# A change to a kernel

A Trainium2 kernel in raw Bass. Each change is traced through the code before it is run; then its result is given, and at the end why.

## The inputs

From the reference program:

~~~python
D_MODEL = 1024
BATCH = 1
SEQ = 256
DEPTH = 2
EPS = 1e-6
A_HEADS = 8
A_DHEAD = 64
A_QK = A_HEADS * 2 * A_DHEAD
A_V = A_HEADS * 2 * A_DHEAD
Q_BLOCK = 128
M_HEADS = 8
M_DQK = 64
M_DV = 128
M_QK = M_HEADS * M_DQK
M_V = M_HEADS * M_DV
CONV_K = 4
CHUNK = 64
F_BIAS_OFFSET = 3.0
D_FF = 2816
FFN_SCALE = 0.5
SPLIT_SIZES = [A_QK, A_QK, A_V, M_QK, M_QK, M_V, M_V, M_HEADS, M_HEADS, 2 * D_MODEL]
SPLIT_IDX = [int(v) for v in np.cumsum(SPLIT_SIZES)[:-1]]
C_IN = int(sum(SPLIT_SIZES))
HEAD_DIM = 64
D_MIX = D_MODEL
GROUP_W = D_MIX // 4
N_HEADS_A = GROUP_W // HEAD_DIM
N_HEADS_B = GROUP_W // HEAD_DIM
N_GROUPS_C = 4
N_GROUPS_D = 4
MOBA_BLOCK = 256
MOBA_TOPK = 3
QBLOCK = 128
ROPE_THETA = 500000.0
ROPE_DIM = HEAD_DIM // 4
SGU_CHUNK = 128
POOL_WINDOWS = (2, 4, 8, 16)
CONV_WIDTH = 3
DN_ALPHA = (2 * DEPTH) ** 0.25
DN_BETA = (8 * DEPTH) ** -0.25
LN_EPS = 1e-5
IN_SPLITS = tuple(int(s) for s in np.cumsum(IN_SIZES)[:-1])
N_IN = int(sum(IN_SIZES))
def setup_inputs(seed=0):
    out = dict(first_inputs(seed))
    for name, value in second_inputs(seed + 1).items():
        if name != "x":
            out[name + "_2"] = value
    return out
def setup_inputs(seed=0):
    import zlib
    import numpy as np
    out = dict(_drawn_inputs(seed))
    spreads = {}
    factors = {'attn_lam_q2': 3.079,
     'conv_b': 2.716,
     'igate_b': 64.0,
     'gate_b': 8.0,
     'b_forget_2': 64.0,
     'sgu_ln_g_2': 8.0,
     'sgu_ln_b_2': 28.806,
     'sgu_b_2': 3.456,
     'pool_scale_2': 2.921,
     'conv_b_2': 6.679}
    for name, (base, spread) in spreads.items():
        noise = np.random.default_rng([zlib.crc32(name.encode()), seed]).standard_normal(out[name].shape)
        drawn = base * np.exp(spread * noise) if base else spread * noise
        out[name] = __import__('jax').numpy.asarray(drawn.astype(out[name].dtype))
    for name, factor in factors.items():
        out[name] = (out[name] * factor).astype(out[name].dtype)
    return out
~~~

## The kernel

This version passes the check below. Parts that the changes do not touch are left out, as marked.

~~~python
# ... lines 1 to 4 stand in the diff
F32R = mybir.dt.float32r
ALU = mybir.AluOpType
ACT = mybir.ActivationFunctionType
AX = mybir.AxisListType
P = 128
T = 256
QT = T // P
D = 1024
KT = D // P
FF = 2816
NF = FF // P
DEPTH = 2
# ... lines 17 to 19 left out
A_SCALE = 64 ** -0.5
HEADS = 8
NEG = -1e30
RING = 4
AHEAD = RING - 1
DOWN_PARTS = -(-NF // KT)
G_UP = 2 * NF // RING
# ... lines 27 to 30 left out
G_MIX2 = 7
G_L2 = G_MIX2 + G_FFN
# ... lines 33 to 40 stand in the diff
    _at += _n
# ... lines 42 to 61 stand in the diff
            size = 4
            for n in shape[1:]:
                size *= n
            here = place[0] if at is None else at
            if at is None:
                place[0] += (size + 63) // 64 * 64
            return nc.alloc_sbuf_tensor_at(name, shape, dt, offset=here), here + (size + 63) // 64 * 64
        def sem(name):
            return ctx.enter_context(nc.semaphore(name))
        w_raw, _ = sb("w_raw", [P, RING, KT * P])
        w_hi, _ = sb("w_hi", [P, RING, KT * P], F32R)
        w_lo, _ = sb("w_lo", [P, RING, KT * P], F32R)
        xr, _ = sb("x_residual", [P, KT, T])
        y, _ = sb("y", [P, KT, T])
        h32, _ = sb("h32", [P, KT, T])
# ... lines 77 to 82 stand in the diff
        rs, _ = sb("rstd", [P, T])
# ... lines 84 to 94 stand in the diff
        act32, _ = sb("act32", [P, 2, T])
        act_hi, _ = sb("act_hi", [P, NF, T], F32R)
        act_lo, _ = sb("act_lo", [P, NF, T], F32R)
        end_ffn = place[0]
        place[0] = region
        qk, _ = sb("qk", [P, 2 * HEADS, T])
        yms_hi, _ = sb("ym_hi", [P, KT, T], F32R, at=region)
        yms_lo, _ = sb("ym_lo", [P, KT, T], F32R, at=region + KT * T * 4)
        v_tok, _ = sb("v_tok", [P, HEADS, QT, P])
        shared2 = place[0]
        mv_tok, _ = sb("mv_tok", [P, HEADS, QT, P])
        gl, _ = sb("gates_merge", [P, 16, T])
        ya_hi, _ = sb("ya_hi", [P, KT, T], F32R)
        ya_lo, _ = sb("ya_lo", [P, KT, T], F32R)
        vT, _ = sb("vT", [P, 2, T])
        sm, _ = sb("scores", [P, 2, 3 * P])
        nmx, _ = sb("neg_max", [P, 4])
        den, _ = sb("row_sums", [P, 4])
        rden, _ = sb("row_scales", [P, 4])
        mx, _ = sb("row_max", [P, 4])
        ya32, _ = sb("ya32", [P, T])
        shared_heads = place[0]
        comb, _ = sb("combined", [P, 3 * P])
        aT, _ = sb("attn_T", [P, 3 * P])
        osq, _ = sb("o_squares", [P, T])
        o_rs, _ = sb("o_rstd", [P, T])
        zw, _ = sb("decay", [P, 3 * P])
        mp, _ = sb("mlstm_p", [P, 3 * P])
        mden, _ = sb("mlstm_den", [P, T])
        mrec, _ = sb("mlstm_rec", [P, T])
        hn, _ = sb("mlstm_h", [P, T])
        heads_end = place[0]
        row_i, _ = sb("row_i", [HEADS, T])
        row_abs, _ = sb("row_abs", [HEADS, T])
        row_l1, _ = sb("row_l1", [HEADS, T])
        row_min, _ = sb("row_min", [HEADS, T])
        scan_f, _ = sb("scan_f", [HEADS, 2, P + T])
        scan_m, _ = sb("scan_m", [HEADS, 2, P + T])
        neg_m, _ = sb("row_neg_m", [HEADS, T])
        row_fm, _ = sb("row_fm", [HEADS, T])
        row_e, _ = sb("row_e", [HEADS, T])
        gT, _ = sb("g_tok", [P, QT, HEADS])
        end_mix = place[0]
        place[0] = shared_heads
        gv, _ = sb("gelu_v", [P, 2, T])
        gu, _ = sb("gelu_u", [P, 2 * T])
        c32, _ = sb("c32", [P, 2 * T])
        r8, _ = sb("sgu_rstd", [P, 8])
        m8, _ = sb("sgu_mean", [P, 8])
        v8, _ = sb("sgu_var", [P, 8])
        assert place[0] <= heads_end
        place[0] = shared2
        aT8, _ = sb("attn_T8", [P, 8, 3 * P])
        xc, _ = sb("sgu_centred", [P, 2 * T])
        sqc, _ = sb("sgu_squares", [P, 2 * T])
        vn, _ = sb("sgu_normed", [P, 2 * T])
        pooled, _ = sb("pooled", [P, 2, T])
        end_mix2 = place[0]
        PAD = 16
        pda, _ = sb("pool_a", [P, 2, PAD + T], at=region + 8 * T * 4)
        pdb, _ = sb("pool_b", [P, 2, PAD + T], at=region + 8 * T * 4 + 2176 + 64)
        d32, _ = sb("d32", [P, 2, T], at=region + 8 * T * 4 + 2 * (2176 + 64))
        place[0] = max(end_ffn, end_mix, end_mix2)
        assert place[0] <= nc.sbuf_usable_end, (place[0], nc.sbuf_usable_end)
        ident = cst[:, CC["ident"]:CC["ident"] + P]
        ones_model = cst[:, CC["ones_model"]:CC["ones_model"] + P]
        ones_head = cst[:, CC["ones_head"]:CC["ones_head"] + P]
        ones = cst[:, CC["ones"]:CC["ones"] + P]
        mask_rows = cst[:, CC["mask_rows"]:CC["mask_rows"] + 3 * P]
        mask_cols = cst[:, CC["mask_cols"]:CC["mask_cols"] + P]
        def p1(name, k=0, n=1):
# ... lines 166 to 171 stand in the diff
        o_tile = [bk[:, 0:T] for bk in bank]
        tr = bank[3]
        raw_full = [sem(f"raw_full{s}") for s in range(RING)]
        hi_ready = sem("hi_ready")
# ... lines 176 to 186 stand in the diff
        rstd_ready = sem("rstd_ready")
        h_ready = sem("h_ready")
# ... lines 189 to 200 stand in the diff
        vt_ready = sem("vt_ready")
        vt_stored = sem("vt_stored")
# ... lines 203 to 292 left out
        def ahead(g, s):
            return (g, s + AHEAD) if s + AHEAD < RING else (g + 1, s + AHEAD - RING)
        U_Q, U_K, U_V, U_MQK, U_MO, U_MV, U_GL, U_PA, U_PM, U_OUT = 0, 8, 16, 24, 32, 40, 48, 64, 72, 80
        A0 = 17
        M0 = A0 + 3 * HEADS + 1
# ... lines 298 to 312 stand in the diff
                        sp.wait_ge(split_done, RING * (g0 + i) + s + 1)
                        sp.dma_start(w_raw[:, s], src(RING * i + s)).then_inc(raw_full[s], 16)
            def rows(w, first):
                return lambda u: w[bass.ds(first + u, 1)].rearrange("a p n -> (a p) n")
            def ffn(g0, w_up, w_down, f):
# ... lines 318 to 332 left out
            sp.dma_start(out, xr[:]).then_inc(stored, 16)
            sp.wait_ge(stored, 16)
        @block.scalar
        def _(act):
            def exp_set():
                nc.scalar.preload_act_table_set("natural_log_exp_and_others")
            def hi_split(g, s, first=False):
                act.wait_ge(raw_full[s], 16 * (g + 1))
# ... lines 341 to 354 stand in the diff
                nb = (l * 3 + i) * KT
                for m in range(KT):
                    act.wait_ge(h_ready, nb + m + 1)
                    nc.scalar.activation(h_hi[:, m], h32[:, m], ACT.Copy).then_inc(hi_act, 1)
            def y_tile(yb, m, b, w, slot):
                nc.scalar.activation(y[:, bass.ds(m, 1)].rearrange("p a t -> p (a t)"), o_tile[b],
                                     ACT.Identity, scale=w)
                act.wait_ge(acc_ready, yb * (KT + 1) + m)
                nc.scalar.activation(y_sqr[:, slot], o_tile[b], ACT.Square).then_inc(y_sq, 1)
# ... lines 364 to 378 stand in the diff
                with act.Fori(0, 2) as i:
                    for mm in range(4):
                        for part in range(DOWN_PARTS):
                            q = DOWN_PARTS * mm + part
# ... lines 383 to 390 stand in the diff
                act.wait_ge(lam_sum, l + 1)
                nc.scalar.activation(lame[:], side[1][:, 0:2], ACT.Exp).then_inc(lam_exp, 1)
                def attn_exp(h):
                    act.wait_ge(nmax_ready, l * HEADS + h + 1)
                    for k, (m, qt) in enumerate(((0, 0), (0, 1), (1, 0), (1, 1))):
                        s = sm[:, m, 0:P] if qt == 0 else sm[:, m, P:3 * P]
                        i = nc.scalar.activation(s, s, ACT.Exp, bias=nmx[:, 2 * m + qt:2 * m + qt + 1],
                                                 scale=A_SCALE, accum_out=den[:, 2 * m + qt:2 * m + qt + 1])
# ... lines 399 to 409 left out
                def gates():
                    act.wait_ge(gates_raw, l + 1)
                    nc.scalar.activation(row_i[:], side[2][0:HEADS, 0:T], ACT.Identity,
                                         bias=p1("igate_b")[0:HEADS]).then_inc(gate_act, 1)
                    nc.scalar.activation(row_abs[:], side[2][32:32 + HEADS, 0:T], ACT.Abs,
                                         bias=p1("fgate_b")[32:32 + HEADS]).then_inc(gate_act, 1)
# ... lines 416 to 457 left out
                for i in range(G_MIX * RING):
# ... lines 459 to 495 left out
                    if U_PM <= i < U_OUT:
                        m = i - U_PM
                        act.wait_ge(proj_done, l * 24 + 8 + 2 * (m + 1))
                        nc.scalar.activation(h_hi[:, m], gl[:, m], ACT.Copy).then_inc(hi_act, 1)
                    if i >= U_OUT:
                        act.wait_ge(unit_done, g0 * RING + i + 1)
# ... lines 502 to 507 stand in the diff
                    act.wait_ge(centred, e * KT + m + 1)
                    nc.scalar.activation(h32[:, m], y[:, m], ACT.Square).then_inc(sq_ready, 1)
                act.wait_ge(stat_ready, E0 + 2 + 2 * e)
                nc.scalar.activation(lnv[:], side[1][:, 0:T], ACT.Ln, bias=eps2[:]).then_inc(lnv_ready, 1)
                act.wait_ge(lnv_ready, E0 + 1 + e)
# ... lines 513 to 520 stand in the diff
                with act.Fori(0, G_UP) as i:
                    g = g0 + i
                    for p in range(2):
                        act.wait_ge(gated, f * NF + i * 2 + p + 1)
                        for half in range(2):
                            s = 2 * p + half
                            hi_split(*ahead(g, s))
                            act.wait_ge(unit_done, g * RING + s + 1)
                            w = par[:, bass.ds(i * 2 + (C2["conv_w"] + 2 * 2 * NF + half * NF + p), 1)]
                            b = par[:, bass.ds(i * 2 + (C2["conv_b"] + half * NF + p), 1)]
                            nc.scalar.activation(cbuf[:, s], o_tile[s], ACT.Identity, scale=w,
                                                 bias=b).then_inc(conv2_base, 1)
# ... lines 533 to 539 left out
            def mixer2(l, g0):
                n28 = l * 18
                def forget():
                    act.wait_ge(f_raw, l + 1)
                    nc.scalar.activation(row_abs[0:4], side[1][0:4, 0:T], ACT.Abs,
                                         bias=p2("b_forget")[0:4]).then_inc(f_act, 1)
# ... lines 546 to 594 left out
                for i in range(G_MIX2 * RING):
# ... lines 596 to 612 left out
                    if i == V_OUT:
# ... lines 614 to 632 stand in the diff
                g = l * G_L2 + G_B2
# ... lines 634 to 636 left out
        def _(dve):
            def lo_split(g, s):
                dve.wait_ge(hi_ready, g * RING + s + 1)
                nc.vector.tensor_tensor(w_lo[:, s], w_raw[:, s], w_hi[:, s].bitcast(F32),
                                        ALU.subtract).then_inc(split_done, 1)
            def pre_norm(l, i, w):
                dve.wait_ge(rstd_ready, l * 6 + 2 * i + 1)
                hb = (l * 4 + (0, 1, 3)[i]) * KT
                nb = (l * 3 + i) * KT
                def rest(m):
                    dve.wait_ge(hi_act, hb + m + 1)
                    nc.vector.tensor_tensor(h_lo[:, m], h32[:, m], h_hi[:, m].bitcast(F32),
                                            ALU.subtract).then_inc(h_split, 1)
                for m in range(KT):
                    nc.vector.scalar_tensor_tensor(out=h32[:, m], in0=xr[:, m], scalar=p1(w, m), in1=rs[:],
                                                   op0=ALU.mult, op1=ALU.mult).then_inc(h_ready, 1)
                    if m > 0:
                        rest(m - 1)
                rest(KT - 1)
            def clear_acc(yb):
                nc.vector.memset(acc[:], 0.0).then_inc(acc_ready, 1)
            def add_squares(yb, m, slot):
# ... lines 659 to 689 stand in the diff
                with dve.Fori(0, 2) as i:
                    for mm in range(4):
                        for part in range(DOWN_PARTS):
# ... lines 693 to 699 stand in the diff
                nc.vector.tensor_tensor(lamp[:, 0:1], p1("lam", 0), p1("lam", 1), ALU.mult)
                nc.vector.tensor_tensor(lamp[:, 1:2], p1("lam", 2), p1("lam", 3), ALU.mult)
                nc.vector.tensor_tensor(wn[:], p1("attn_norm"), p1("one_minus_lam_init"),
                                        ALU.mult).then_inc(lam_step, 1)
                dve.wait_ge(lam_exp, l + 1)
                nc.vector.scalar_tensor_tensor(out=nlam[:, 0:1], in0=lame[:, 1:2], scalar=lame[:, 0:1],
                                               in1=p1("lam_init"), op0=ALU.subtract,
                                               op1=ALU.subtract).then_inc(lam_ready, 1)
# ... lines 708 to 840 left out
                for i in range(G_MIX * RING):
# ... lines 842 to 874 left out
                    if i == U_OUT:
# ... lines 876 to 882 stand in the diff
                                               op1=ALU.add).then_inc(z_ready, 1)
                dve.wait_ge(z_ready, l * (2 * KT) + (i * KT + 5) + m)
                dve.wait_ge(acc_ready, (l * 2 + i) * (KT + 1) + (Y0 + 1) + m)
                nc.vector.tensor_tensor(acc[:], acc[:], z, ALU.add).then_inc(acc_ready, 1)
            def layer_norm(l, i, g):
                e = l * 2 + i
                dve.wait_ge(stat_ready, E0 + 1 + 2 * e)
                for m in range(KT):
                    nc.vector.tensor_tensor(y[:, m], xr[:, m], stat, ALU.subtract).then_inc(centred, 1)
                dve.wait_ge(rstd_ready, E0 + 1 + e)
                def rest(m):
                    dve.wait_ge(hi_act, H0 + KT + e * KT + m + 1)
# ... lines 895 to 901 stand in the diff
                rest(KT - 2)
                rest(KT - 1)
            def conv_ffn(l, g0):
                f = l + 4
                with dve.Fori(0, G_UP) as i:
                    g = g0 + i
                    for p in range(2):
# ... lines 909 to 922 left out
                        dve.wait_ge(act_split, f * NF + i * 2 + p + 1)
                        dve.wait_ge(conv2_done, l * (2 * NF) + i * 4 + 2 * p + 6)
# ... lines 925 to 930 stand in the diff
                        for part in range(DOWN_PARTS):
                            q = DOWN_PARTS * mm + part
                            lo_split(*ahead(g0 + G_UP + i * DOWN_PARTS + q // RING, q % RING))
                        dve.wait_ge(unit_done, (g0 + G_UP + i * DOWN_PARTS) * RING + DOWN_PARTS * (mm + 1))
                        add_residual(l, 1, i * 4 + mm, o_tile[mm])
                layer_norm(l, 1, "ln2_g")
            def mixer2(l, g0):
# ... lines 938 to 1022 left out
                for i in range(G_MIX2 * RING):
# ... lines 1024 to 1049 left out
                    if i >= V_OUT:
                        dve.wait_ge(unit_done, g0 * RING + i + 1)
                        add_residual(l, 0, i - V_OUT, o_tile[i % 3])
# ... lines 1053 to 1087 stand in the diff
                nc.gpsimd.tensor_tensor(hi, src, ones_t, ALU.mult).then_inc(rounded, 1)
                pool.wait_ge(rounded, n)
                nc.gpsimd.tensor_tensor(lo, src, hi.bitcast(F32), ALU.subtract).then_inc(done, 1)
# ... lines 1091 to 1093 left out
            def ffn(l, w):
                f = l * 2 + w
                with pool.Fori(0, G_UP) as i:
                    for p in range(2):
                        pool.wait_ge(gated, f * NF + i * 2 + p + 3)
                        j = i * 2 + p
# ... lines 1100 to 1105 stand in the diff
                                        ones[0:HEADS].unsqueeze(1).to_broadcast([HEADS, 2, P]), ALU.subtract)
# ... lines 1107 to 1111 left out
                for h in range(HEADS):
                    pool.wait_ge(mw_ready, n8 + h + 1)
                    nc.gpsimd.tensor_tensor(zw[:, 0:P], zw[:, 0:P], mask_cols, ALU.mult).then_inc(mwm_ready, 1)
                    nc.gpsimd.tensor_tensor(zw[:, T:], zw[:, T:], mask_cols, ALU.mult).then_inc(mwm_ready, 1)
# ... lines 1116 to 1121 stand in the diff
                      n8 * 2 + HEADS + h + 1, ym_split)
            def conv_ffn(l):
                f = l + 4
                with pool.Fori(0, G_UP) as i:
                    for p in range(2):
                        pool.wait_ge(gated, f * NF + i * 2 + p + 3)
# ... lines 1128 to 1131 left out
            def mixer2(l):
# ... lines 1133 to 1174 left out
                          cd_rounded, l * 4 + ct + 1, cd_split)
                pool.wait_ge(d_ready, l + 1)
# ... lines 1177 to 1183 stand in the diff
                    .then_inc(par_in, 16)
                ffn(l, 0)
                pool.wait_ge(consts_in, 16)
                pool.wait_ge(unit_done, (l * G_L1 + G_FFN) * RING)
# ... lines 1188 to 1199 left out
        def _(pe):
            def product(dst, s, k, hi, lo, first, last):
                w = slice(k * P, (k + 1) * P)
                nc.tensor.matmul(dst, w_hi[:, s, w], hi, start=first, stop=False)
                nc.tensor.matmul(dst, w_hi[:, s, w], lo, start=False, stop=False)
                return nc.tensor.matmul(dst, w_lo[:, s, w], hi, start=False, stop=last)
            def unit(g, s):
                pe.wait_ge(split_done, g * RING + (s + 1 + RING))
            def model_unit(dst, s, hi, lo, waits=None):
                for k in range(KT):
                    if waits:
                        waits(k)
                    r = product(dst, s, k, hi[:, k], lo[:, k], k == 0, k == KT - 1)
                r.then_inc(unit_done, 1)
            def pre_norm(l, i):
                for m in range(KT):
                    pe.wait_ge(sq_ready, (l * 3 + i) * KT + m + 1)
                    r = nc.tensor.matmul(stat, ones_model, h32[:, m], start=(m == 0), stop=(m == KT - 1))
                r.then_inc(stat_ready, 1)
            def post_norm(yb):
                pe.wait_ge(acc_ready, yb * (KT + 1) + KT + 1)
                nc.tensor.matmul(stat, ones_model, acc[:], start=True, stop=True).then_inc(stat_ready, 1)
# ... lines 1222 to 1240 stand in the diff
                            unit(g0 + G_UP + i * DOWN_PARTS + q // RING, s)
                            ks = range(KT * part, min(KT * (part + 1), NF))
                            pe.wait_ge(act_split, f * NF + ks[-1] + 3)
# ... lines 1244 to 1246 left out
                            r.then_inc(unit_done, 1)
                post_norm(yb)
            def mixer(l, g0):
                pre_norm(l, 1)
                n8 = l * HEADS
                hb = (l * 4 + 1) * KT
# ... lines 1253 to 1433 left out
            def mixer2(l, g0):
# ... lines 1435 to 1525 left out
                for i in range(G_MIX2 * RING):
# ... lines 1527 to 1559 left out
                    else:
# ... lines 1561 to 1565 left out
                        for n, k in enumerate(K_OUT):
                            if i == V_OUT:
                                pe.wait_ge(cd_split if k >= 4 else ab_split, l * 4 + k % 4 + 1)
# ... lines 1569 to 1579 stand in the diff
                pe.wait_ge(par_in, l * 16 + 16 * (DEPTH + 1))
# ... lines 1581 to 1583 left out
def cols(a):
    import numpy as np
    return np.ascontiguousarray(a.reshape(-1, P).T)
# ... lines 1587 to 1623 left out
def pack1(v, l):
    import math
    import numpy as np
# ... lines 1627 to 1635 stand in the diff
    put("lam_init", np.full((P, 1), lam_init, np.float32))
    put("one_minus_lam_init", np.full((P, 1), 1.0 - lam_init, np.float32))
    put("conv_w", cols(v["conv_w"][l]))
# ... lines 1639 to 1643 left out
    w = np.zeros((P, KT, 2, 32), np.float32)
# ... lines 1645 to 1650 stand in the diff
    q, k, va, mqk, mv, mo, gl = (w[:, a:b] for a, b in ((0, 1024), (1024, 2048), (2048, 3072), (3072, 4096),
                                                        (4096, 5120), (5120, 6144), (6160, 8208)))
    return np.concatenate([tiles(a) for a in (q, k, va, mqk, mo, mv, gl, v["w_proj_a"][l], v["w_proj_m"][l],
# ... lines 1654 to 1664 left out
def pack2(v, l):
    import numpy as np
# ... lines 1667 to 1674 stand in the diff
    w[:, :, 0:4] = v["w_in_2"][l][:, 1536:1540].reshape(KT, P, 4).transpose(1, 0, 2)
# ... lines 1676 to 1686 left out
def mix2(v, l):
    import numpy as np
    w = v["w_in_2"][l]
# ... lines 1690 to 1696 stand in the diff
    both = range(DEPTH)
# ... lines 1698 to 1703 stand in the diff
        "w_down1": np.concatenate([down_units(b) for _, b in ffns]),
        "w_mix1": np.concatenate([mix1(v, l) for l in both]),
        "w_mix2": np.concatenate([mix2(v, l) for l in both]),
# ... lines 1707 to 1720 left out
~~~

## The check

Each version is built for the chip and then run in the instruction-level simulator with its race detector on. The run must end, and the outputs must be finite and agree with the reference within bounds. A version can fail by a data race, a semaphore race, a deadlock, NaN or inf, wrong values, a read of memory that it has not written, or a refusal by the build. The simulator fills memory that was never written with NaN and refuses most reads of bytes that still belong to an earlier tile. The race detector takes semaphore waits and drains, with what follows from them, as order. Queue order serves between TensorE's matmuls and transposes, except in the row-tile case below; on another engine it does not order a compute instruction's write after an earlier compute instruction's read, whatever the distance. It also counts as data races, when nothing orders them, two engines on one PSUM bank and 32-partition quadrant, reads included; two matmuls from different row tiles of one tiling mode into one bank and quadrant; and two Pool instructions in which different Q7 cores both read or both write the same 16 partitions, the cores being counted from each operand's start partition. A wait on an engine's compute instruction covers its earlier compute instructions. Most reads of SBUF or PSUM bytes last written under another tensor's name are refused, padding included.

## Change 1, to the kernel above

~~~diff
--- before.py
+++ after.py
@@ -1,4 +1,5 @@
 import concourse.bass as bass
+import math
 from concourse import mybir
 from contextlib import ExitStack
 F32 = mybir.dt.float32
@@ -33,8 +34,7 @@
 G_B2 = DEPTH * G_L1
 C1 = {}
 _at = 0
-for _name, _n in (("ffn1_pre", KT), ("ffn1_post", KT), ("mix_pre", KT), ("mix_post", KT), ("ffn2_pre", KT),
-                  ("ffn2_post", KT), ("attn_norm", 1), ("one_minus_lam_init", 1), ("lam_init", 1),
+for _name, _n in (("mix_pre", KT), ("mix_post", KT), ("attn_norm", 1), ("one_minus_lam_init", 1), ("lam_init", 1),
                   ("mlstm_norm", HEADS), ("conv_w", 32), ("conv_b", 8), ("gate_b", 16), ("lam", 4),
                   ("igate_b", 1), ("fgate_b", 1), ("w_gates", KT * 64)):
     C1[_name] = _at
@@ -42,20 +42,27 @@
 N1 = _at
 C2 = {}
 _at = 0
-for _name, _n in (("ln1_g", KT), ("ln1_b", KT), ("ln2_g", KT), ("ln2_b", KT), ("conv_w", 3 * 2 * NF),
+for _name, _n in (("conv_w", 3 * 2 * NF),
                   ("conv_b", 2 * NF), ("pool_scale", 2), ("b_forget", 1), ("w_forget", KT * 32),
                   ("sgu_w", 4 * P), ("pool_w", 2 * P), ("sgu_g", T), ("sgu_b_ln", T), ("sgu_b", P)):
     C2[_name] = _at
     _at += _n
 N2 = _at
+GAINS1 = ("ffn1_pre", "ffn1_post", "ffn2_pre", "ffn2_post")
+GAINS2 = ("ln1_g", "ln1_b", "ln2_g", "ln2_b")
+G_ONE = DEPTH * len(GAINS1) * KT
+G_SECOND = G_ONE + KT
+NG = G_SECOND + DEPTH * len(GAINS2) * KT
+X_DVE = 5
+X_POOL = KT - X_DVE
 CC = {}
 _at = 0
-for _name, _n in (("ident", P), ("ones_model", P), ("ones_head", P), ("ones", P), ("mask_rows", 3 * P),
+for _name, _n in (("ones_model", P), ("ones", P), ("ident", P), ("ones_head", P), ("mask_rows", 3 * P),
                   ("mask_cols", P), ("rot_cos", T), ("rot_sin", T), ("rot_swap", P), ("inv_count", 2 * T)):
     CC[_name] = _at
     _at += _n
 NC = _at
-def build(nc, x, consts, params1, params2, w_up1, w_down1, w_mix1, w_mix2, w_up2, w_down2, out):
+def build(nc, x, consts, gains, params1, params2, w_up1, w_down1, w_mix1, w_mix2, w_up2, w_down2, out):
     with ExitStack() as ctx:
         place = [(nc.sbuf_base + 63) // 64 * 64]
         def sb(name, shape, dt=F32, at=None):
@@ -77,6 +84,7 @@
         h_hi, _ = sb("h_hi", [P, KT, T], F32R)
         h_lo, _ = sb("h_lo", [P, KT, T], F32R)
         cst, _ = sb("constants", [P, NC])
+        gn, _ = sb("gains", [P, NG])
         par, _ = sb("params", [P, max(N1, N2)])
         acc, _ = sb("acc_squares", [P, T])
         y_sqr, _ = sb("y_squares", [P, 2, T])
@@ -84,11 +92,12 @@
         lnv, _ = sb("ln_variance", [P, T])
         eps1, _ = sb("eps1", [P, 1])
         eps2, _ = sb("eps2", [P, 1])
+        ln_half, _ = sb("ln_half", [P, 1])
         wn, _ = sb("attn_norm_scaled", [P, 1])
         lamp, _ = sb("lam_products", [P, 2])
         lame, _ = sb("lam_exp", [P, 2])
         nlam, _ = sb("neg_lam", [P, 2])
-        spare, _ = sb("credits", [P, 16])
+        spare, _ = sb("credits", [P, 32])
         region = place[0]
         silu_g, _ = sb("silu_g", [P, 2, T])
         cbuf, _ = sb("conv_tiles", [P, RING, T])
@@ -166,6 +175,10 @@
             return par[:, C1[name] + k:C1[name] + k + n]
         def p2(name, k=0, n=1):
             return par[:, C2[name] + k:C2[name] + k + n]
+        def g1(l, name, m):
+            return gn[:, bass.ds(l * (len(GAINS1) * KT) + m + GAINS1.index(name) * KT, 1)]
+        def g2(l, name, m):
+            return gn[:, bass.ds(l * (len(GAINS2) * KT) + m + (G_SECOND + GAINS2.index(name) * KT), 1)]
         bank = [ctx.enter_context(nc.psum_tensor(f"stream{i}", [P, 512], F32)) for i in range(4)]
         side = [ctx.enter_context(nc.psum_tensor(f"side{i}", [P, 512], F32)) for i in range(4)]
         stat = side[0][:, 0:T]
@@ -176,11 +189,14 @@
         split_done = sem("split_done")
         unit_done = sem("unit_done")
         consts_in = sem("consts_in")
-        x_in = sem("x_in")
+        ones_in = sem("ones_in")
+        gains_in = sem("gains_in")
+        x_in = [sem(f"x_in{q}") for q in range(4)]
         par_in = sem("par_in")
         par_free = sem("par_free")
         init = sem("init")
         x_ready = sem("x_ready")
+        x_pool = sem("x_pool")
         sq_ready = sem("sq_ready")
         stat_ready = sem("stat_ready")
         lnv_ready = sem("lnv_ready")
@@ -189,12 +205,15 @@
         hi_act = sem("hi_act")
         h_split = sem("h_split")
         silu_done = sem("silu_done")
+        gate_scaled = sem("gate_scaled")
+        up_scaled = sem("up_scaled")
         gated = sem("gated")
         act_rounded = sem("act_rounded")
         act_split = sem("act_split")
         y_sq = sem("y_sq")
         acc_ready = sem("acc_ready")
         y_scaled = sem("y_scaled")
+        y_pool = sem("y_pool")
         mix_evict = sem("mix_evict")
         conv_step = sem("conv_step")
         conv_done = sem("conv_done")
@@ -298,15 +317,17 @@
         V_CV, V_CU, V_DP, V_AQ, V_AK, V_BQ, V_BK, V_AV, V_BV, V_NONE, V_OUT = 0, 2, 4, 6, 8, 10, 12, 14, 16, 18, 20
         S2 = V_BQ
         H0 = 4 * DEPTH * KT
-        X0 = KT * (1 + 3 * DEPTH)
-        Q0 = 3 * DEPTH * KT
+        X0 = X_DVE * (1 + 3 * DEPTH)
+        Q0 = (3 * DEPTH + 1) * KT
         E0 = 6 * DEPTH
         Y0 = 3 * DEPTH * (KT + 1)
         K_OUT = (4, 5, 6, 7, 0, 1, 2, 3)
         @block.sync
         def _(sp):
-            sp.dma_start(cst[:], consts).then_inc(consts_in, 16)
-            sp.dma_start(xr[:], x).then_inc(x_in, 16)
+            sp.dma_start(gn[:], gains).then_inc(gains_in, 16)
+            for q in range(4):
+                sp.dma_start(xr[:, 2 * q:2 * q + 2], x[:, 2 * q:2 * q + 2]).then_inc(x_in[q], 16)
+            sp.dma_start(cst[:, 0:2 * P], consts[:, 0:2 * P]).then_inc(ones_in, 16)
             def stream(g0, groups, src):
                 with sp.Fori(0, groups) as i:
                     for s in range(RING):
@@ -341,14 +362,26 @@
                 if not first:
                     act.wait_ge(unit_done, RING * g + (s - AHEAD))
                 nc.scalar.activation(w_hi[:, s], w_raw[:, s], ACT.Copy).then_inc(hi_ready, 1)
-            def rstd(e, eps, dst, src):
+            def rstd(e, eps, dst, src, ln_scale=None):
                 act.wait_ge(stat_ready, e + 1)
                 nc.scalar.activation(lnv[:], src, ACT.Ln, bias=eps).then_inc(lnv_ready, 1)
                 act.wait_ge(lnv_ready, e + 1)
-                nc.scalar.activation(dst, lnv[:], ACT.Exp, scale=-0.5).then_inc(rstd_ready, 1)
+                nc.scalar.activation(dst, lnv[:], ACT.Exp, scale=-0.5,
+                                     bias=ln_scale if ln_scale is not None else 0.0).then_inc(rstd_ready, 1)
+            def x_tile(n, m):
+                if m < X_DVE:
+                    act.wait_ge(x_ready, n * X_DVE + m + 1)
+                else:
+                    act.wait_ge(x_pool, n * X_POOL + m - X_DVE + 1)
+            def raw_operand(l, w, wait_x):
+                for m in range(KT):
+                    wait_x(m)
+                    nc.scalar.activation(h_hi[:, m], xr[:, m], ACT.Identity,
+                                         scale=g1(l, f"ffn{w + 1}_pre", m)).then_inc(hi_act, 1)
+                    nc.scalar.activation(h32[:, m], xr[:, m], ACT.Square).then_inc(sq_ready, 1)
             def pre_norm(l, i):
                 for m in range(KT):
-                    act.wait_ge(x_ready, (l * 3 + i) * KT + m + 1)
+                    x_tile(l * 3 + i, m)
                     nc.scalar.activation(h32[:, m], xr[:, m], ACT.Square).then_inc(sq_ready, 1)
                 rstd(l * 6 + 2 * i, eps1[:], rs[:], stat)
                 hb = (l * 4 + (0, 1, 3)[i]) * KT
@@ -364,15 +397,15 @@
             def ffn(l, w, g0):
                 i_sub = 2 * w
                 f = l * 2 + w
-                pre_norm(l, i_sub)
+                rstd(l * 6 + 2 * i_sub, eps1[:], rs[:], stat)
                 nc.scalar.preload_act_table_set("silu_and_others")
                 with act.Fori(0, G_UP) as i:
                     g = g0 + i
                     for p in range(2):
                         hi_split(*ahead(g, 2 * p))
                         act.wait_ge(gated, f * NF + i * 2 + p + 1)
-                        act.wait_ge(unit_done, g * RING + 2 * p + 1)
-                        nc.scalar.activation(silu_g[:, p], o_tile[2 * p], ACT.Silu).then_inc(silu_done, 1)
+                        act.wait_ge(gate_scaled, f * NF + i * 2 + p + 3)
+                        nc.scalar.activation(silu_g[:, p], cbuf[:, p], ACT.Silu).then_inc(silu_done, 1)
                         hi_split(*ahead(g, 2 * p + 1))
                 exp_set()
                 yb = l * 3 + i_sub
@@ -383,8 +416,8 @@
                             hi_split(*ahead(g0 + G_UP + i * DOWN_PARTS + q // RING, q % RING))
                         act.wait_ge(unit_done, (g0 + G_UP + i * DOWN_PARTS) * RING + DOWN_PARTS * (mm + 1))
                         m = i * 4 + mm
-                        y_tile(yb, m, mm, par[:, bass.ds(m + C1[f"ffn{w + 1}_post"], 1)], mm % 2)
-                rstd(l * 6 + 2 * i_sub + 1, eps1[:], rs[:], stat)
+                        y_tile(yb, m, mm, g1(l, f"ffn{w + 1}_post", m), mm % 2)
+                rstd(l * 6 + 2 * i_sub + 1, eps1[:], rs[:], stat, ln_half[:])
             def mixer(l, g0):
                 pre_norm(l, 1)
                 n64 = l * 64
@@ -502,6 +535,7 @@
                         m = i - U_OUT
                         y_tile(l * 3 + 1, m, i % 3, p1("mix_post", m), m % 2)
                 rstd(l * 6 + 3, eps1[:], rs[:], stat)
+                raw_operand(l, 1, lambda m: x_tile(l * 3 + 2, m))
             def layer_norm(l, i, g, b):
                 e = l * 2 + i
                 for m in range(KT):
@@ -513,8 +547,8 @@
                 nc.scalar.activation(rs[:], lnv[:], ACT.Exp, scale=-0.5).then_inc(rstd_ready, 1)
                 for m in range(KT):
                     act.wait_ge(scaled2, e * KT + m + 1)
-                    nc.scalar.activation(xr[:, m], y[:, m], ACT.Identity, bias=p2(b, m)).then_inc(x_ready, 1)
-                    nc.scalar.activation(h_hi[:, m], y[:, m], ACT.Identity, bias=p2(b, m)).then_inc(hi_act, 1)
+                    nc.scalar.activation(xr[:, m], y[:, m], ACT.Identity, bias=g2(l, b, m)).then_inc(x_ready, 1)
+                    nc.scalar.activation(h_hi[:, m], y[:, m], ACT.Identity, bias=g2(l, b, m)).then_inc(hi_act, 1)
             def conv_ffn(l, g0):
                 f = l + 4
                 nc.scalar.preload_act_table_set("silu_and_others")
@@ -614,19 +648,19 @@
                         value_hi(2)
                         value_hi(3)
                 layer_norm(l, 0, "ln1_g", "ln1_b")
-            act.wait_ge(init, 2)
+            exp_set()
+            act.wait_ge(init, 3)
+            act.wait_ge(gains_in, 16)
+            raw_operand(0, 0, lambda m: act.wait_ge(x_in[m // 2], 16))
             for s in range(AHEAD):
                 hi_split(0, s, first=True)
             with act.Fori(0, DEPTH) as l:
-                exp_set()
-                act.wait_ge(par_in, l * 16 + 16)
                 g = l * G_L1
                 ffn(l, 0, g)
+                act.wait_ge(par_in, l * 16 + 16)
                 mixer(l, g + G_FFN)
                 ffn(l, 1, g + G_FFN + G_MIX)
-            for m in range(KT):
-                act.wait_ge(x_ready, X0 - KT + m + 1)
-                nc.scalar.activation(h_hi[:, m], xr[:, m], ACT.Copy).then_inc(hi_act, 1)
+                raw_operand(l + 1, 0, lambda m: x_tile(l * 3 + 3, m))
             with act.Fori(0, DEPTH) as l:
                 nc.scalar.preload_act_table_set("gelu_and_others")
                 act.wait_ge(par_in, l * 16 + 16 * (DEPTH + 1))
@@ -659,31 +693,49 @@
                 dve.wait_ge(y_sq, yb * KT + m + 5)
                 dve.wait_ge(acc_ready, yb * (KT + 1) + m + 1)
                 nc.vector.tensor_tensor(acc[:], acc[:], y_sqr[:, slot], ALU.add).then_inc(acc_ready, 1)
-            def post_norm(l, i, scale):
+            def post_norm(l, i, rest=None):
                 dve.wait_ge(rstd_ready, l * 6 + 2 * i + 2)
-                yb = (l * 3 + i) * KT
+                yb = (l * 3 + i) * X_DVE
                 def update(m):
                     dve.wait_ge(y_scaled, yb + m + 1)
-                    nc.vector.scalar_tensor_tensor(out=xr[:, m], in0=y[:, m], scalar=scale, in1=xr[:, m],
-                                                   op0=ALU.mult, op1=ALU.add).then_inc(x_ready, 1)
-                for m in range(KT):
+                    nc.vector.tensor_tensor(xr[:, m], y[:, m], xr[:, m], ALU.add).then_inc(x_ready, 1)
+                for m in range(X_DVE):
                     nc.vector.tensor_tensor(y[:, m], y[:, m], rs[:], ALU.mult).then_inc(y_scaled, 1)
                     if m > 0:
                         update(m - 1)
-                update(KT - 1)
+                    if rest and m > 1:
+                        rest(m - 2)
+                update(X_DVE - 1)
+                if rest:
+                    for m in range(X_DVE - 2, KT):
+                        rest(m)
+            def raw_rest(l, w, hb):
+                def rest(m):
+                    dve.wait_ge(hi_act, hb + m + 1)
+                    nc.vector.scalar_tensor_tensor(out=h_lo[:, m], in0=xr[:, m], scalar=g1(l, f"ffn{w + 1}_pre", m),
+                                                   in1=h_hi[:, m].bitcast(F32), op0=ALU.mult,
+                                                   op1=ALU.subtract).then_inc(h_split, 1)
+                return rest
             def ffn(l, w, g0):
                 i_sub = 2 * w
                 f = l * 2 + w
-                pre_norm(l, i_sub, f"ffn{w + 1}_pre")
+                dve.wait_ge(rstd_ready, l * 6 + 2 * i_sub + 1)
                 with dve.Fori(0, G_UP) as i:
                     g = g0 + i
                     for p in range(2):
+                        n = f * NF + i * 2 + p
                         lo_split(*ahead(g, 2 * p))
+                        dve.wait_ge(silu_done, n + 1)
+                        dve.wait_ge(unit_done, g * RING + 2 * p + 1)
+                        nc.vector.tensor_tensor(cbuf[:, p], o_tile[2 * p], rs[:], ALU.mult).then_inc(gate_scaled, 1)
                         lo_split(*ahead(g, 2 * p + 1))
-                        dve.wait_ge(act_split, f * NF + i * 2 + p + 1)
-                        dve.wait_ge(silu_done, f * NF + i * 2 + p + 3)
                         dve.wait_ge(unit_done, g * RING + 2 * p + 2)
-                        nc.vector.tensor_tensor(act32[:, p], silu_g[:, p], o_tile[2 * p + 1],
+                        nc.vector.tensor_tensor(cbuf[:, 2 + p], o_tile[2 * p + 1], rs[:],
+                                                ALU.mult).then_inc(up_scaled, 1)
+                        dve.wait_ge(act_split, n + 1)
+                        dve.wait_ge(silu_done, n + 3)
+                        dve.wait_ge(up_scaled, n + 3)
+                        nc.vector.tensor_tensor(act32[:, p], silu_g[:, p], cbuf[:, 2 + p],
                                                 ALU.mult).then_inc(gated, 1)
                 yb = l * 3 + i_sub
                 clear_acc(yb)
@@ -693,7 +745,7 @@
                             q = DOWN_PARTS * mm + part
                             lo_split(*ahead(g0 + G_UP + i * DOWN_PARTS + q // RING, q % RING))
                         add_squares(yb, i * 4 + mm, mm % 2)
-                post_norm(l, i_sub, 0.5)
+                post_norm(l, i_sub, raw_rest(l + 1, 0, (l * 4 + 4) * KT) if w else None)
             def mixer(l, g0):
                 pre_norm(l, 1, "mix_pre")
                 n8 = l * HEADS
@@ -876,7 +928,7 @@
                         clear_acc(l * 3 + 1)
                     if i >= U_OUT:
                         add_squares(l * 3 + 1, i - U_OUT, (i - U_OUT) % 2)
-                post_norm(l, 1, 1.0)
+                post_norm(l, 1, raw_rest(l, 1, (l * 4 + 3) * KT))
             def add_residual(l, i, m, b):
                 z = xr[:, bass.ds(m, 1)].rearrange("p a t -> p (a t)")
                 nc.vector.scalar_tensor_tensor(out=z, in0=z, scalar=ALPHA, in1=b, op0=ALU.mult,
@@ -895,7 +947,7 @@
                     nc.vector.tensor_tensor(h_lo[:, m], xr[:, m], h_hi[:, m].bitcast(F32),
                                             ALU.subtract).then_inc(h_split, 1)
                 for m in range(KT):
-                    nc.vector.scalar_tensor_tensor(out=y[:, m], in0=y[:, m], scalar=p2(g, m), in1=rs[:],
+                    nc.vector.scalar_tensor_tensor(out=y[:, m], in0=y[:, m], scalar=g2(l, g, m), in1=rs[:],
                                                    op0=ALU.mult, op1=ALU.mult).then_inc(scaled2, 1)
                     if m > 1:
                         rest(m - 2)
@@ -925,6 +977,7 @@
                         dve.wait_ge(silu_done, f * NF + i * 2 + p + 3)
                         nc.vector.tensor_tensor(act32[:, p], silu_g[:, p], cbuf[:, 2 * p + 1],
                                                 ALU.mult).then_inc(gated, 1)
+                nc.vector.memset(spare[:, 10:11], 0.0).then_inc(par_free, 1)
                 nc.vector.memset(acc[:], 0.0).then_inc(acc_ready, 1)
                 with dve.Fori(0, 2) as i:
                     for mm in range(4):
@@ -1053,35 +1106,35 @@
                 layer_norm(l, 0, "ln1_g")
             nc.vector.memset(eps1[:], EPS).then_inc(init, 1)
             nc.vector.memset(eps2[:], LN_EPS).then_inc(init, 1)
+            nc.vector.memset(ln_half[:], math.log(0.5)).then_inc(init, 1)
             nc.vector.memset(spare[:, 15:16], 0.0).then_inc(par_free, 1)
             nc.vector.memset(spare[:, 8:9], 0.0).then_inc(y_sq, 4)
             nc.vector.memset(spare[:, 11:12], 0.0).then_inc(z_ready, 4)
             nc.vector.memset(spare[:, 12:13], 0.0).then_inc(conv2_done, 4)
-            dve.wait_ge(x_in, 16)
-            nc.vector.memset(spare[:, 9:10], 0.0).then_inc(x_ready, KT)
+            dve.wait_ge(gains_in, 16)
+            rest = raw_rest(0, 0, 0)
+            for m in range(KT):
+                dve.wait_ge(x_in[m // 2], 16)
+                rest(m)
+            nc.vector.memset(spare[:, 9:10], 0.0).then_inc(x_ready, X_DVE)
             for s in range(AHEAD):
                 lo_split(0, s)
             with dve.Fori(0, DEPTH) as l:
-                dve.wait_ge(par_in, l * 16 + 16)
                 g = l * G_L1
                 ffn(l, 0, g)
+                dve.wait_ge(par_in, l * 16 + 16)
                 mixer(l, g + G_FFN)
+                nc.vector.memset(spare[:, 10:11], 0.0).then_inc(par_free, 1)
                 ffn(l, 1, g + G_FFN + G_MIX)
-                nc.vector.memset(spare[:, 10:11], 0.0).then_inc(par_free, 1)
-            for m in range(KT):
-                dve.wait_ge(hi_act, H0 + m + 1)
-                nc.vector.tensor_tensor(h_lo[:, m], xr[:, m], h_hi[:, m].bitcast(F32),
-                                        ALU.subtract).then_inc(h_split, 1)
             with dve.Fori(0, DEPTH) as l:
                 dve.wait_ge(par_in, l * 16 + 16 * (DEPTH + 1))
                 g = l * G_L2 + G_B2
                 mixer2(l, g)
                 conv_ffn(l, g + G_MIX2)
-                dve.wait_ge(x_ready, X0 + (l + 1) * (2 * KT))
-                nc.vector.memset(spare[:, 10:11], 0.0).then_inc(par_free, 1)
         @block.gpsimd
         def _(pool):
-            credits = ((split_done, RING), (silu_done, 2), (gated, 2), (act_split, 2), (vt_ready, 2), (vt_stored, 1))
+            credits = ((split_done, RING), (silu_done, 2), (gated, 2), (act_split, 2), (vt_ready, 2), (vt_stored, 1),
+                       (gate_scaled, 2), (up_scaled, 2))
             for k, (s, n) in enumerate(credits):
                 nc.gpsimd.memset(spare[:, k:k + 1], 0.0).then_inc(s, n)
             def split(src, hi, lo, rounded, n, done):
@@ -1100,6 +1153,14 @@
                         hi = act_hi[:, bass.ds(j, 1)].rearrange("p a (b t) -> p (a b) t", b=2)
                         lo = act_lo[:, bass.ds(j, 1)].rearrange("p a (b t) -> p (a b) t", b=2)
                         split(halves(act32[:, p]), hi, lo, act_rounded, f * NF + j + 1, act_split)
+                post_norm(l, 2 * w)
+            def post_norm(l, i):
+                pool.wait_ge(rstd_ready, l * 6 + 2 * i + 2)
+                for k, m in enumerate(range(X_DVE, KT)):
+                    n = (l * 3 + i) * X_POOL + k + 1
+                    nc.gpsimd.tensor_tensor(y[:, m], y[:, m], rs[:], ALU.mult).then_inc(y_pool, 1)
+                    pool.wait_ge(y_pool, n)
+                    nc.gpsimd.tensor_tensor(xr[:, m], y[:, m], xr[:, m], ALU.add).then_inc(x_pool, 1)
             def mixer(l):
                 n8 = l * HEADS
                 nc.gpsimd.tensor_tensor(scan_f[:, :, 0:P], ones[0:HEADS].unsqueeze(1).to_broadcast([HEADS, 2, P]),
@@ -1116,6 +1177,7 @@
                     if h > 0:
                         ym(n8, h - 1)
                 ym(n8, HEADS - 1)
+                post_norm(l, 1)
             def ym(n8, h):
                 pool.wait_ge(ym_ready, n8 + h + 1)
                 split(halves(ya32[:]), halves(yms_hi[:, h]), halves(yms_lo[:, h]), side_rounded,
@@ -1177,7 +1239,11 @@
                 for ct in range(2):
                     split(halves(d32[:, ct]), halves(ya_hi[:, 6 + ct]), halves(ya_lo[:, 6 + ct]),
                           cd_rounded, l * 4 + ct + 3, cd_split)
-            pool.wait_ge(consts_in, 16)
+            pool.wait_ge(x_in[3], 16)
+            nc.gpsimd.memset(spare[:, 16:17], 0.0).then_inc(x_pool, X_POOL)
+            pool.wait_ge(raw_full[AHEAD - 1], 16)
+            pool.dma_start(cst[:, 2 * P:], consts[:, 2 * P:]).then_inc(consts_in, 16)
+            pool.wait_ge(ones_in, 16)
             with pool.Fori(0, DEPTH) as l:
                 pool.wait_ge(par_free, l + 1)
                 pool.dma_start(par[:, 0:N1], params1[bass.ds(l, 1)].rearrange("a p n -> (a p) n")) \
@@ -1222,19 +1288,34 @@
             def ffn(l, w, g0):
                 i_sub = 2 * w
                 f = l * 2 + w
-                pre_norm(l, i_sub)
                 hb = (l * 4 + 3 * w) * KT
-                with pe.Fori(0, G_UP) as i:
+                def squares(k):
+                    pe.wait_ge(sq_ready, (l * 3 + i_sub) * KT + k + 1)
+                    r = nc.tensor.matmul(stat, ones_model, h32[:, k], start=(k == 0), stop=(k == KT - 1))
+                    if k == KT - 1:
+                        r.then_inc(stat_ready, 1)
+                def up_group(i, first=False):
                     for s in range(RING):
                         unit(g0 + i, s)
-                        pe.wait_ge(gated if s % 2 else silu_done, f * NF + i * 2 + s // 2 + 1)
-                        model_unit(o_tile[s], s, h_hi, h_lo,
-                                   (lambda k: pe.wait_ge(h_split, hb + k + 1)) if s == 0 else None)
+                        pe.wait_ge(up_scaled if s % 2 else gate_scaled, f * NF + i * 2 + s // 2 + 1)
+                        if first and s == 0:
+                            for k in range(KT):
+                                pe.wait_ge(h_split, hb + k + 1)
+                                r = product(o_tile[s], s, k, h_hi[:, k], h_lo[:, k], k == 0, k == KT - 1)
+                                if k < KT - 1:
+                                    squares(k)
+                            r.then_inc(unit_done, 1)
+                            squares(KT - 1)
+                        else:
+                            model_unit(o_tile[s], s, h_hi, h_lo)
+                up_group(0, first=True)
+                with pe.Fori(1, G_UP) as i:
+                    up_group(i)
                 yb = l * 3 + i_sub
                 with pe.Fori(0, 2) as i:
                     for mm in range(4):
                         pe.wait_ge(y_sq, yb * KT + i * 4 + mm + 1)
-                        pe.wait_ge(gated if mm % 2 else silu_done, f * NF + NF + 1 + mm // 2)
+                        pe.wait_ge(up_scaled if mm % 2 else gate_scaled, f * NF + NF + 1 + mm // 2)
                         for part in range(DOWN_PARTS):
                             q = DOWN_PARTS * mm + part
                             s = q % RING
@@ -1569,11 +1650,12 @@
                             r = product(o_tile[i % 3], s, k, ya_hi[:, k], ya_lo[:, k], n == 0, n == KT - 1)
                         r.then_inc(unit_done, 1)
                 layer_norm(l, 0)
-            pe.wait_ge(consts_in, 16)
+            pe.wait_ge(ones_in, 16)
             with pe.Fori(0, DEPTH) as l:
-                pe.wait_ge(par_in, l * 16 + 16)
                 g = l * G_L1
                 ffn(l, 0, g)
+                pe.wait_ge(consts_in, 16)
+                pe.wait_ge(par_in, l * 16 + 16)
                 mixer(l, g + G_FFN)
                 ffn(l, 1, g + G_FFN + G_MIX)
             with pe.Fori(0, DEPTH) as l:
@@ -1627,9 +1709,7 @@
     c = np.zeros((P, N1), np.float32)
     def put(name, a):
         c[:a.shape[0], C1[name]:C1[name] + a.shape[1]] = a
-    for name, key in (("ffn1_pre", "ffn1_norm_pre"), ("ffn1_post", "ffn1_norm_post"), ("mix_pre", "mix_norm_pre"),
-                      ("mix_post", "mix_norm_post"), ("ffn2_pre", "ffn2_norm_pre"),
-                      ("ffn2_post", "ffn2_norm_post"), ("attn_norm", "attn_norm_w"),
+    for name, key in (("mix_pre", "mix_norm_pre"), ("mix_post", "mix_norm_post"), ("attn_norm", "attn_norm_w"),
                       ("mlstm_norm", "mlstm_norm_w"), ("conv_b", "conv_b"), ("gate_b", "gate_b")):
         put(name, cols(v[key][l]))
     lam_init = 0.8 - 0.6 * math.exp(-0.3 * l)
@@ -1645,6 +1725,11 @@
     w[:, :, :, 0:HEADS] = g
     put("w_gates", w.reshape(P, KT * 64))
     return c
+def pack_gains(v):
+    import numpy as np
+    first = [cols(v[n.replace("_", "_norm_")][l]) for l in range(DEPTH) for n in GAINS1]
+    second = [cols(v[n + "_2"][l]) for l in range(DEPTH) for n in GAINS2]
+    return np.concatenate(first + [np.ones((P, KT), np.float32)] + second, axis=1)
 def mix1(v, l):
     import numpy as np
     w = v["w_in"][l]
@@ -1667,8 +1752,7 @@
     c = np.zeros((P, N2), np.float32)
     def put(name, a):
         c[:a.shape[0], C2[name]:C2[name] + a.shape[1]] = a
-    for name, key in (("ln1_g", "ln1_g_2"), ("ln1_b", "ln1_b_2"), ("ln2_g", "ln2_g_2"), ("ln2_b", "ln2_b_2"),
-                      ("conv_w", "conv_w_2"), ("conv_b", "conv_b_2"), ("pool_scale", "pool_scale_2")):
+    for name, key in (("conv_w", "conv_w_2"), ("conv_b", "conv_b_2"), ("pool_scale", "pool_scale_2")):
         put(name, cols(v[key][l]))
     put("b_forget", v["b_forget_2"][l][:, None])
     w = np.zeros((P, KT, 32), np.float32)
@@ -1690,7 +1774,7 @@
     aq, ak, av, bq, bk, bv, cu, cv, dp = (w[:, a:a + 256] for a in (0, 256, 512, 768, 1024, 1280, 1540, 1796, 2052))
     none = np.zeros((2, P, D), np.float32)
     return np.concatenate([tiles(a) for a in (cv, cu, dp, aq, ak, bq, bk, av, bv)] + [none, tiles(v["w_o_2"][l])])
-_INS = ["x", "consts", "params1", "params2", "w_up1", "w_down1", "w_mix1", "w_mix2", "w_up2", "w_down2"]
+_INS = ["x", "consts", "gains", "params1", "params2", "w_up1", "w_down1", "w_mix1", "w_mix2", "w_up2", "w_down2"]
 def layout(v):
     import numpy as np
     ffns = [(v[n + "_w_gu"][l], v[n + "_w_down"][l]) for l in range(DEPTH) for n in ("ffn1", "ffn2")]
@@ -1698,6 +1782,7 @@
     return {
         "x": model_in(v["x"][0]),
         "consts": constants(),
+        "gains": pack_gains(v),
         "params1": np.stack([pack1(v, l) for l in both]),
         "params2": np.stack([pack2(v, l) for l in both]),
         "w_up1": np.concatenate([up_units(a) for a, _ in ffns]),
~~~

### Trace

1. The hunks, in order.
 - `math` is imported. C1 and C2 lose the norm gains. GAINS1/2, G_ONE, G_SECOND, NG and X_DVE=5/X_POOL=3 appear. CC is reordered.
 - SBUF gains `gn` and `ln_half`, and `spare` grows to 32 columns.
 - `g1`/`g2` index `gn`. New semaphores are `ones_in`, `gains_in`, `x_in[4]`, `x_pool`, `gate_scaled`, `up_scaled` and `y_pool`.
 - X0 and Q0 change. SP splits its loads.
 - ACT: `rstd` takes a bias, `raw_operand` is added, Silu reads `cbuf`, layer norm uses `g2`.
 - DVE: 5-tile `post_norm`, `raw_rest`, scaled gate and up tiles, earlier `par_free`.
 - Pool: 3-tile `post_norm`, late constants load, more credits.
 - PE: squares interleaved with unit 0, first up group peeled.
 - Host: `pack_gains` and the input list.

2. Gains indexing. DEPTH*4*KT = 64 = G_ONE, G_SECOND = 72, NG = 136. The last call `g1(l + 1, "ffn1_pre", m)` at l=1 gives 64+m, the `np.ones` columns, which turns the old plain Copy into a multiply by 1. `g2(1,"ln2_b",7)` = 32+7+72+24 = 135, the last column. `"ffn1_pre".replace("_","_norm_")` gives the old key, and `_INS` and `build` agree in order.

3. Space.
 - Weight rings 49152, five model buffers 40960, cst 8704.
 - `gn` 576, `par` max(601,1843)*4 padded to 7424, then acc/y_sqr/rs/lnv 5120.
 - Small tiles: eps1, eps2, ln_half, wn, lamp, lame, nlam at 64 each, spare 128: 576. `region` is at 112512 past the base.
 - Mixer up to `shared_heads` 71936, heads 11264, rows and scans 13376: 96576.
 - The end is 209088 past the base, 576 more than before. The Trainium skill's SBUF page gives about 208 KiB usable, 212992. That leaves 3904 bytes less the unseen base, so it fits unless the base is large.

4. Arithmetic. `h_hi` is rounded x*g, `h_lo` is x*g-h_hi, and the product is multiplied by rs per token before Silu and on the up half. The norm factor commutes with the contraction. exp(-0.5 ln v + ln 0.5) is half the rstd, which replaces scale 0.5; the mixer keeps 1.0 through no `ln_scale`.

5. Counts.
 - `sq_ready` gets 8 at the start, then 8 each from mixer, raw(l,1) and raw(l+1,0): 8+24*2 = 56 = Q0.
 - `hi_act` per layer is 32. raw(l,1) starts at (4l+3)*8 and raw(l+1,0) at (4l+4)*8; the final one runs from 64 to 72, as H0 expects.
 - `x_ready` is 5+30 = 35 = X0.
 - `x_pool` has credit 3, and `x_tile(1,5)` asks 4, the first real add.
 - In `post_norm` the loop does rest 0,1,2 at m=2,3,4, then 3 to 7.

6. Banks in the up loop. PE waits `gate_scaled >= n+1` for bank 0 or 2. With credit 2, entry n-2, the same bank, has been read: n=0 asks 1, n=2 asks 3, n=21 asks 22. Down tile mm=0 asks NF+1, entry 20, bank 0; mm=3 asks `up_scaled` NF+2, entry 21, bank 3. The second trip is held by `y_sq` with credit 4. No bank is shared by two engines at once. Stat is in `side[0]`, apart from bank 0, so interleaved squares do not clear the unit's bits.

7. Does DVE overwrite `cbuf[:, 2 + p]` while its own multiply of n-2 still reads it? `act_split` and `silu_done n+3` come after the write, so neither serves. But `lo_split(*ahead(g, 2*p+1))` comes before it and waits `hi_ready`, whose ACT instruction stands after `act.wait_ge(gated, n+1)`. Credit 2 makes that entry n-2. At n=2 ACT needs gated 3, the first real multiply. The chain DVE, ACT, DVE orders it. For `cbuf[:, p]`, `silu_done >= n+1` covers Silu n-2, and read-after-write is held by `gate_scaled n+3` and `up_scaled n+3`.

8. Deadlock in that loop? ACT's second hi_split follows Silu n, which waits for gate scaling n. DVE does that scaling before the second lo_split. Scaling n needs unit 2p, whose slot was split three units earlier. At the start ACT runs `raw_operand`, DVE runs rest, then both split slots 0 to 2. PE's unit 0 needs those, `ones_in` and Pool's credits; its stat then frees `rstd`. No cycle.

9. Pool tiles. Pool reads rs and writes y and xr for m=5..7 after `rstd_ready`, which follows ACT's y tiles. ACT overwrites rs only after `x_tile` for all eight tiles, the last waiting `x_pool`. `y_pool` orders multiply before add. All operands start at partition 0, so each Q7 core keeps its own 16 partitions, and all are in SBUF, which the Trainium skill's GPSIMD page requires. Pool's initial wait names only `x_in[3]`, yet xr tile 5 comes with `x_in[2]`; ACT waited for it before the `rstd_ready` that Pool waits on, so it closes.

10. h32, h_hi, h_lo and xr reuse. raw(l,1) writes h_hi after x updates, which follow post-norm stat and all U_OUT matmuls. h32 squares are read by PE before its later up units. DVE's rest reads xr before raising `h_split`, and the next xr write lies beyond PE's whole feed-forward, or after the last call beyond `mixer2`'s units before `V_OUT`. ACT reads xr before `sq_ready`, likewise consumed; the final unused squares precede ACT's later splits in its queue, on which every unit from `mixer2`'s unit 3 on waits.

11. Constants. Formerly the `par` DMA followed a Pool wait on `consts_in`; now it does not. Can DVE read masks or rotary columns too early? PE waits `consts_in` before `mixer`, whose stat leads to `rstd_ready`, on which DVE's mixer `pre_norm` waits first. ACT takes the same `stat_ready`. Before that DVE reads no `cst` column. Pool's own use in `ffn` is `ones`, inside columns 0:2P, after `ones_in`.

12. `par` reuse. Values are 1, 2, 3 in the first loop, then 4 and 5; second-loop loads presumably need 3 and 4 (the lines are left out). After the mixer, `ffn(l,1)` reads only `gn`. ACT's `mix_post` reads precede the `rstd_ready` that DVE waited on. In `conv_ffn` the release follows the last `silu_done` wait, after ACT's conv reads, and layer norm now reads `gn`. The removed `x_ready` wait is covered by DVE's `hi_act` waits, each following ACT's xr write.

13. New semaphores. PE's first waits of 1 and 2 on the scaled counts can be met only by Pool's credit: DVE's first increments need those units finished. `raw_full[2] >= 16` is met by the first load, as the next waits for its split. `spare` columns 6, 7 and 16 are unused elsewhere in the printed lines.

14. Region and legality. `cbuf` is written by DVE before each read, after a unit that PE issued past the whole mixer, so the old qk and yms readers are done. DVE scaling takes one PSUM input. Run-time scalar columns on DVE resemble ACT's existing ones; the builder's view of them is not printed.

15. Weighing. No fault was found. The riskiest access is DVE's rewrite of `cbuf[:, 2 + p]`, closed by the `hi_ready` wait in `lo_split(*ahead(g, 2 * p + 1))` behind ACT's `gated` wait. What is left is the unseen base in the space sum and waits in omitted lines. The forecast is that the version passes.

Verdict before the run: it passes the check (chance of passing: 82 in 100).

### Result

The version deadlocked.

~~~text
DeadlockException: Deadlock detected!
simulate(): machine quiescent with 13 timeline(s) still parked — deadlock:
  Core 0: DVE waits for ACT, ACT waits for DVE.
  The program has branches, so an instruction said to be still to come may never run.
  Core 0: DVE is stuck at I-3848 (TensorTensor, kernel.py:682): hi_act (Sem124) is 8 and must be >= 9. ACT I-1055 (Activation, kernel.py:391) would add 1, but ACT is stuck at it; 47 more instructions would add to it.
  Core 0: ACT is stuck at I-1055 (Activation, kernel.py:391): h_ready (Sem123) is 2 and must be >= 9. DVE I-3837 (TensorScalarPtr, kernel.py:685) adds 1 on each pass of its loop, and DVE is stuck in that loop at I-3848; 7 more instructions would add to it.
  Core 0: PL is stuck at I-6817 (TensorTensor, kernel.py:1141): o_normed (Sem164) is 0 and must be >= 1. DVE I-4200 (TensorScalarPtr, kernel.py:849) would add 1, but comes 172 instructions after I-3848, where DVE is stuck; 7 more instructions would add to i
~~~

## Trying a fix

DVE at I-3848 needs `hi_act` 9 and has 8; ACT at I-1055 would supply it, but needs `h_ready` 9 and has 2. These are the mixer's `pre_norm` at l=0. ACT computes `nb = (l * 3 + i) * KT` = 8, so its first wait is 9. DVE raises `h_ready` for m=0 and m=1, then `rest(0)` stops at `hi_act`. The change removed both feed-forward calls of `pre_norm`, which gave `h_ready` 8 each; 8 per layer remain. The trace's counts omit `h_ready`. The repair must make ACT's base `l * KT`. Raising the count instead would need artificial increments. DVE's `hb` is right, because `raw_operand` keeps `hi_act` at 32 per layer; its own `nb` has no printed use. The cut Pool line is a consequence.

~~~diff
--- before.py
+++ after.py
@@ -386,5 +386,5 @@
                 rstd(l * 6 + 2 * i, eps1[:], rs[:], stat)
                 hb = (l * 4 + (0, 1, 3)[i]) * KT
-                nb = (l * 3 + i) * KT
+                nb = l * KT
                 for m in range(KT):
                     act.wait_ge(h_ready, nb + m + 1)
~~~

ACT now asks `h_ready` for 1 to 8 at l=0 and 9 to 16 at l=1, which are exactly DVE's mixer increments, so each tile's `hi_act` follows and `rest(m)` proceeds. No memory or new semaphore is added. The run had not passed the first mixer's norm, so a race or wrong count in the raw second feed-forward, the Pool tiles or the left-out lines may still be hidden; the printed counts agree, which favours a pass. Chance of passing: 77 in 100.

The patched version passed the check.

The run confirms that waits based on `nb = l * KT` end the deadlock, and the check found no second fault behind it; the patched version was not run on a chip. It cures the fault, adds no order beyond each Copy following its own h32 write, and gives up no part of the change. DVE's `pre_norm` still holds an `nb` with no printed use, which could be deleted.

## Why change 1 failed

The deciding rule, from the code and the message, is that a wait for a cumulative count can be met only if the increments that do not themselves depend on that wait reach the count. At l=0, before the change, the first feed-forward's `pre_norm` had already supplied the 8 counts that the old base in ACT's `pre_norm` skips. A chip would hang too (not run): the Trainium skill's debugging page names unsatisfiable semaphore waits as a cause of hangs.

The trace in hindsight. Step 5 went wrong by omission. It recounted `sq_ready`, `hi_act`, `x_ready` and `x_pool`, but not `h_ready`, and step 1 never listed the removed producer calls. The printed code allowed the count: `.then_inc(h_ready, 1)` stands in DVE's `pre_norm`, the diff deletes that function's call in `ffn`, and `act.wait_ge(h_ready, nb + m + 1)` stands in ACT's `pre_norm`, in lines that the change does not touch.

Step 8 found "No cycle" for the feed-forward loop only; the mixer's opening, the next user of the pair, was never traced wait by wait. Step 11 relied on DVE's mixer `pre_norm` for the constants and still did not count its semaphores. The space sum of step 3 recounts correctly. Step 15's "No fault was found" and the pass forecast were false. The patched version passed with this one base corrected, so the run showed no second fault.

To carry over. When a change removes calls of a helper that raises a cumulative semaphore, recount that semaphore at every remaining wait, including waits in unchanged lines whose target is computed from the old number of calls per layer.
